# A change to a kernel

A Trainium2 kernel in raw Bass. Each change is traced through the code before it is run; then its result is given, and at the end why.

## The inputs

From the reference program:

~~~python
D_MODEL = 1024
BATCH = 1
SEQ = 256
DEPTH = 2
GRID_W = 64
CTX_LEN = 256
N_MIXERS = 4
Q_BLOCK = 128
CHUNK = 64
ROPE_THETA = 10000.0
NORM_EPS = 1e-6
N_MOD = 9
D_FF = 2816
DIFF_HEADS = 8
DIFF_HEAD_DIM = D_MODEL // DIFF_HEADS // 2
RET_HEADS = 4
RET_KEY_DIM = D_MODEL // RET_HEADS
RET_VAL_DIM = 2 * D_MODEL // RET_HEADS
HGRN_EXPAND = 128
HGRN_HEADS = D_MODEL // HGRN_EXPAND
HGRN_KEY_DIM = HGRN_EXPAND
HGRN_VAL_DIM = D_MODEL // HGRN_HEADS
GQA_HEAD_DIM = 128
GQA_Q_HEADS = D_MODEL // GQA_HEAD_DIM
GQA_KV_HEADS = 2
GQA_GROUP = GQA_Q_HEADS // GQA_KV_HEADS
kernel_name = "hybrid_interleaved_diffusion_trunk"
_drawn_inputs = setup_inputs
def setup_inputs(seed: int = 0) -> dict:
    key = jax.random.key(seed)
    ks = jax.random.split(key, 32)
    D, F = D_MODEL, D_FF
    cnt = [len(range(m, DEPTH, N_MIXERS)) for m in range(N_MIXERS)]
    nA, nB, nC, nD = cnt
    def nrm(i, shape, scale):
        return jax.random.normal(ks[i], shape, jnp.float32) * scale
    gqa_in = D + 2 * GQA_KV_HEADS * GQA_HEAD_DIM
    return {
        "x": nrm(0, (BATCH, SEQ, D), 1.0),
        "c": nrm(1, (BATCH, D), 1.0),
        "ctx": nrm(2, (BATCH, CTX_LEN, D), 1.0),
        "c_ctx": nrm(3, (D,), 1.0),
        "mod_w": nrm(4, (DEPTH, D, N_MOD * D), 0.5 * D ** -0.5),
        "mod_b": nrm(5, (DEPTH, N_MOD * D), 0.02),
        "ffn1_w13": nrm(6, (DEPTH, D, 2 * F), D ** -0.5),
        "ffn1_w2": nrm(7, (DEPTH, F, D), F ** -0.5),
        "ffn2_w13": nrm(8, (DEPTH, D, 2 * F), D ** -0.5),
        "ffn2_w2": nrm(9, (DEPTH, F, D), F ** -0.5),
        "diff_w_in": nrm(10, (nA, D, 3 * D), D ** -0.5),
        "diff_w_out": nrm(11, (nA, D, D), D ** -0.5),
        "diff_lambda": nrm(12, (nA, 4, DIFF_HEAD_DIM), 0.1),
        "diff_subln_g": 1.0 + nrm(13, (nA, 2 * DIFF_HEAD_DIM), 0.02),
        "ret_w_in": nrm(14, (nB, D, 6 * D), D ** -0.5),
        "ret_w_out": nrm(15, (nB, 2 * D, D), (2 * D) ** -0.5),
        "ret_decay_exp": 5.0 + jnp.arange(RET_HEADS, dtype=jnp.float32) + nrm(16, (nB, 2, RET_HEADS), 0.1),
        "hgrn_w_in": nrm(17, (nC, D, 5 * D), D ** -0.5),
        "hgrn_w_out": nrm(18, (nC, D, D), D ** -0.5),
        "hgrn_lb_logits": nrm(19, (DEPTH, D), 0.1),
        "hgrn_norm_g": 1.0 + nrm(20, (nC, HGRN_VAL_DIM), 0.02),
        "gqa_w_in": nrm(21, (nD, D, gqa_in), D ** -0.5),
        "gqa_w_out": nrm(22, (nD, D, D), D ** -0.5),
        "gqa_q_norm_g": 1.0 + nrm(23, (nD, GQA_HEAD_DIM), 0.02),
        "gqa_k_norm_g": 1.0 + nrm(24, (nD, GQA_HEAD_DIM), 0.02),
        "final_norm_g": 1.0 + nrm(25, (D,), 0.02),
    }
def setup_inputs(seed=0):
    import zlib
    import numpy as np
    out = dict(_drawn_inputs(seed))
    spreads = {}
    factors = {'diff_lambda': 3.766, 'diff_subln_g': 8.0, 'final_norm_g': 2.808}
    for name, (base, spread) in spreads.items():
        noise = np.random.default_rng([zlib.crc32(name.encode()), seed]).standard_normal(out[name].shape)
        drawn = base * np.exp(spread * noise) if base else spread * noise
        out[name] = __import__('jax').numpy.asarray(drawn.astype(out[name].dtype))
    for name, factor in factors.items():
        out[name] = (out[name] * factor).astype(out[name].dtype)
    return out
~~~

## The kernel

This version passes the check below. Parts that the changes do not touch are left out, as marked.

~~~python
from contextlib import ExitStack
import concourse.bass as bass
from concourse import mybir
import numpy as np
ALU = mybir.AluOpType
ACT = mybir.ActivationFunctionType
AX = mybir.AxisListType
F32 = mybir.dt.float32
F32R = mybir.dt.float32r
P = 128
D = 1024
DT = D // P
LAT = 256
# ... lines 14 to 76 left out
    def add(kind, q=0, s=0, sa=0, sb=0, n=0, x=0, u=0, **kw):
# ... lines 78 to 114 left out
    for before, ph in zip(phases, phases[1:]):
# ... lines 116 to 125 left out
def trunk(nc, tokens, columns, cond_rows, row_params, mod_start, mod_rows, f1_w13, f1_w2, f2_w13, f2_w2,
# ... lines 127 to 131 left out
    with ExitStack() as stack:
# ... lines 133 to 145 left out
        ones = sb("ones", [P, P])
# ... lines 147 to 159 left out
        later, earlier, twice = (modw[:, n * 2 * LAT:(n + 1) * 2 * LAT].rearrange("p (k t) -> p k t", k=2)
                                 for n in range(3))
# ... lines 162 to 187 left out
        start_sq = [part(TOK) for _ in range(DT)]
# ... lines 189 to 217 left out
        one_less, left, lgam, nlgam, corr = (cols(2 * RH) for _ in range(5))
        bias_f, bias_b = cols(2 * RH), cols(2 * RH)
        unit_raw = cols(8).rearrange("p (u t j) -> p u t j", u=2, t=2)
        pt = stack.enter_context(nc.psum_tensor("pt", [P, 8, TOK], F32))
        SUM, BC = 7, 6
# ... lines 223 to 298 left out
        def start_out(tile):
            return pt[:, (SUM, 4, 5)[start_made_order.index(tile) % 3], 0:2]
# ... lines 301 to 306 left out
        def raw_count(late, pair, s):
            if not late:
                return 2 * pair + s - 1
            return pair - late_pair + 1 + (2 * late_pair - 2 if s == 0 else 0)
# ... lines 311 to 314 left out
        def _(sp):
# ... lines 316 to 392 left out
        def _(pool):
            nc.gpsimd.memset(ones[:], 1.0).then_inc(ones_ready, 1)
# ... lines 395 to 454 left out
        def _(act):
# ... lines 456 to 458 left out
            def split(pair, s, rows=DT, late=False, pieces=(0, 1)):
                act.wait_ge(chunk_done, 2 * pair + s - 1)
                for p in pieces:
                    part_rows, k0 = halves_of(rows)[p], p * halves_of(rows)[0]
                    slot = raw_slot(late, s, p)
                    act.wait_ge(raw_landed[slot], 16 * raw_count(late, pair, s))
# ... lines 465 to 514 left out
            for n_ph, ph in enumerate(phases):
# ... lines 516 to 562 left out
                elif kind == "up":
                    def pair(i):
# ... lines 565 to 572 left out
                    pair(0)
                    with act.Fori(1, UP_PAIRS) as i:
                        pair(i)
# ... lines 576 to 674 left out
        def _(dve):
# ... lines 676 to 713 left out
            def norm_mean(at, blocks, bank):
                dve.wait_ge(sum_ready, at + 1)
                mean(var[:, blocks], pt[:, bank, 0:blocks.stop - blocks.start], D).then_inc(var_ready, 1)
# ... lines 717 to 794 left out
            def start_columns(d):
                if d < START_PE_SCALES:
                    dve.wait_ge(start_made, start_made_order.index(("scale", d)) + 1)
# ... lines 798 to 803 left out
                dve.wait_ge(start_made, start_made_order.index(("shift", d)) + 1)
# ... lines 805 to 814 left out
            for n_ph, ph in enumerate(phases):
# ... lines 816 to 910 left out
                elif kind == "up":
                    u0 = ph["unit"]
                    def pair(i, units, unit_first=False):
# ... lines 914 to 932 left out
                    pair(0, False, unit_first=ph["units"] > 0)
                    beside = 1 + ph["units"] // 2
                    if beside > 1:
                        with dve.Fori(1, beside) as i:
                            pair(i, True)
                        late_bias(u0 + ph["units"] - 1, 0)
                    if beside < UP_PAIRS:
                        with dve.Fori(beside, UP_PAIRS) as i:
                            pair(i, False)
# ... lines 942 to 973 left out
                elif kind in ("diff_v", "ret_v"):
# ... lines 975 to 990 left out
                    def rope(r, bank, tile, table):
                        cos, sin = table
                        dve.wait_ge(swapped, r + 1)
                        nc.vector.tensor_tensor(tmp[:, bank % 2, 0:LAT], pt[:, bank, 0:LAT], sin, ALU.mult).then_inc(rope_terms, 1)
                        nc.vector.tensor_tensor(tile, tile, cos, ALU.mult).then_inc(rope_terms, 1)
                        dve.wait_ge(rope_terms, 2 * r + 2)
                        nc.vector.tensor_tensor(tile, tile, tmp[:, bank % 2, 0:LAT], ALU.add).then_inc(roped, 1)
# ... lines 998 to 1014 left out
                elif kind == "diff_attn":
# ... lines 1016 to 1045 left out
                    def mean_o(h):
                        dve.wait_ge(o_summed, h + 1)
                        dve.wait_ge(mass_squared, h + 1)
                        nc.vector.scalar_tensor_tensor(hvar[:, TT * h:TT * (h + 1)], pt[:, SUM, 0:TT], 1.0 / P,
                                                       mass_eps[:, TT * (h % 2):TT * (h % 2 + 1)], ALU.mult,
                                                       ALU.add).then_inc(hvar_ready, 1)
                    def scale_o(h):
# ... lines 1053 to 1056 left out
                        nc.vector.scalar_tensor_tensor(tmp[:, 2 + h % 2, :], orawd[:, h, :], subg, pt[:, SUM, :],
# ... lines 1058 to 1072 left out
                elif kind == "ret_attn":
# ... lines 1074 to 1080 left out
                            decay_products(h)
                        dve.wait_ge(dec_done, 2 * h + 2)
                        dve.wait_ge(rscored, h + 1)
                        if h >= 2:
                            dve.wait_ge(rpv, h - 1)
                        nc.vector.scalar_tensor_tensor(aTr[:, h % 2].rearrange("p k t -> p (k t)"),
                                                       pt[:, 2 * (h % 2):2 * (h % 2) + 2, :].rearrange("p k t -> p (k t)"),
                                                       RK ** -0.5, dec[:, h % 2].rearrange("p k t -> p (k t)"),
                                                       ALU.mult, ALU.mult).then_inc(rprobs, 1)
                        if h:
                            copy_r(h - 1)
                    copy_r(RH - 1)
                    dve.wait_ge(rsummed, RH)
                    mean(hvar[:, 0:2 * RH], pt[:, SUM, 0:2 * RH], RV).then_inc(rvar, 1)
                    rest(2 * (q0 + 1), 0, late=late)
                    dve.wait_ge(rbcast, 1)
                    for h in range(RH):
                        nc.vector.tensor_tensor(orawr[:, 4 * h:4 * h + 4, :], orawr[:, 4 * h:4 * h + 4, :],
                                                pt[:, 4 + h:5 + h, 0:LAT].broadcast_to([P, 4, LAT]),
                                                ALU.mult).then_inc(rscaled, 1)
                elif kind == "ret_gate":
                    dve.wait_ge(rscaled, RH)
                    def gate_pair(i):
                        for s in range(2):
                            if not (isinstance(i, int) and s == 0):
                                rest(2 * (q0 + i + 1) + s, s, late=late)
                            for t in range(2):
                                dve.wait_ge(evac[s], 2 * (s0[s] + i) + t + 1)
                                dve.wait_ge(x_ready, ph["x"] + 4 * i + 2 * s + t - 1)
                                nc.vector.tensor_tensor(tmp[:, 2 + t, 0:LAT], tmp[:, t, 0:LAT],
                                                        row(orawr, 4 * i + 2 * s + t), ALU.mult).then_inc(gated, 1)
                            for t in range(2):
                                tile = 4 * i + 2 * s + t
                                dve.wait_ge(gate_hi, tile + 1)
                                nc.vector.tensor_tensor(row(ol, tile), tmp[:, 2 + t, 0:LAT], row(oh, tile).bitcast(F32),
                                                        ALU.subtract).then_inc(x_ready, 1)
                    gate_pair(0)
                    with dve.Fori(1, 4) as i:
                        gate_pair(i)
        @block.tensor
        def _(pe):
            def products(chunk, s, out_set, use, nk, hi, lo, T, start, stop, between=None, by_row=None):
                def one(t, k, parts):
                    a, b = start and k == 0, stop and k == nk - 1
                    cut = slice(t * P, (t + 1) * P)
                    bank = pt[:, 2 * out_set + t, 0:T]
                    if "hi" in parts:
                        if t == 0:
                            piece(chunk, k)
                        if a:
                            claim(out_set, use, t)
                    if "hi" in parts:
                        nc.tensor.matmul(bank, wh[:, s, k, cut], hi(k), start=a, stop=False)
                        nc.tensor.matmul(bank, wl[:, s, k, cut], hi(k), start=False, stop=False)
                    if "lo" in parts:
                        return nc.tensor.matmul(bank, wh[:, s, k, cut], lo(k), start=False, stop=b)
                if by_row:
                    for k in range(nk):
                        by_row[0](k)
                        one(0, k, ("hi",))
                        one(1, k, ("hi",))
                        by_row[1](k)
                        a = one(0, k, ("lo",))
                        b = one(1, k, ("lo",))
                    if stop:
                        a.then_inc(first_tile_done[out_set], 1)
                else:
                    for k in range(nk):
                        a = one(0, k, ("hi", "lo"))
                    if stop:
                        a.then_inc(first_tile_done[out_set], 1)
                    if between:
                        between()
                    for k in range(nk):
                        b = one(1, k, ("hi", "lo"))
                b.then_inc(chunk_done, 1)
            def claim(s, set_use, t):
                if not (isinstance(set_use, int) and set_use == 0):
                    pe.wait_ge(evac[s], 2 * set_use - 1 + t)
            def piece(chunk, k):
# ... lines 1161 to 1172 stand in the diff
                for s in range(2):
                    pe.wait_ge(lo_ready, 2 * (d // (DT // 2)) + s + 1)
                    if s == 0:
                        pe.wait_ge(x_hi_done, halves * (d + 1))
                    for t in range(2):
                        cut, bank = slice(t * P, (t + 1) * P), pt[:, 2 * s + t, :]
                        nc.tensor.matmul(bank, wh[:, s, d, cut], xh[:, d, :], start=(d == 0), stop=False)
                        nc.tensor.matmul(bank, wl[:, s, d, cut], xh[:, d, :], start=False, stop=False)
                pe.wait_ge(x_ready, d + 1)
                for s in range(2):
                    for t in range(2):
                        cut, bank = slice(t * P, (t + 1) * P), pt[:, 2 * s + t, :]
                        ins = nc.tensor.matmul(bank, wh[:, s, d, cut], xl[:, d, :], start=False, stop=(d == DT - 1))
                        if d == DT - 1:
                            ins.then_inc((first_tile_done[s], chunk_done)[t], 1)
            def x_tiles(T):
                return (lambda k: xh[:, k, 0:T]), (lambda k: xl[:, k, 0:T])
            def sum_r(h):
                pe.wait_ge(rsquared, h + 1)
                for b in range(2):
                    for e in range(4):
                        at = e * LAT + b * P
                        ins = nc.tensor.matmul(pt[:, SUM, 2 * h + b:2 * h + b + 1],
                                               tmp[:, at // TOK, at % TOK:at % TOK + P], ones[:, 0:1],
                                               start=(e == 0), stop=(e == 3))
                ins.then_inc(rsummed, 1)
            def spread_r():
                pe.wait_ge(rrstd, 1)
                pe.wait_ge(rcopied, RH)
                for h in range(RH):
                    for b in range(LAT // P):
                        column = hrstd[:, 2 * h + b:2 * h + b + 1]
                        ins = nc.tensor.matmul(pt[:, 4 + h, b * P:(b + 1) * P], column.broadcast_to([P, P]), ident,
                                               start=True, stop=True)
                ins.then_inc(rbcast, 1)
            def linear_pair(ph, i, T, beside=()):
                hi, lo = x_tiles(T)
                for s in range(2):
                    products(2 * (ph["q"] + i) + s, s, s, (ph["sa"], ph["sb"])[s] + i, DT, hi, lo, T, True, True,
                             beside[s] if s < len(beside) else None)
            def first_pair(ph, halves, second):
                norm = ph["before"]
                for half in halves:
                    cut = slice(half * LAT, (half + 1) * LAT)
                    for s in range(2):
                        for k in range(DT):
                            if half == 0:
                                piece(2 * ph["q"] + s, k)
                            pe.wait_ge(x_hi_done, norm["xh"] + half * DT + k + 1)
                            for t in range(2):
                                if half == 0 and k == 0:
                                    claim(s, (ph["sa"], ph["sb"])[s], t)
                                for w in (wh, wl):
                                    nc.tensor.matmul(pt[:, 2 * s + t, cut], w[:, s, k, t * P:(t + 1) * P], xh[:, k, cut],
                                                     start=(k == 0 and w is wh), stop=False)
                            pe.wait_ge((x_even, x_odd)[k % 2], norm["xp"] + half * DT // 2 + k // 2 + 1)
                            for t in range(2):
                                ins = nc.tensor.matmul(pt[:, 2 * s + t, cut], wh[:, s, k, t * P:(t + 1) * P], xl[:, k, cut],
                                                       start=False, stop=(k == DT - 1))
                                if half == halves[-1] and k == DT - 1:
                                    ins.then_inc((first_tile_done[s], chunk_done)[t], 1)
                            if second and half == 0 and s == 1 and k == 1:
                                half_sums(norm, 1)
                            if second and half == 0 and s == 1 and k == 4:
                                half_spread(norm, 1)
            def half_sums(norm, half):
                pe.wait_ge(unit_step, UNIT_STEPS * (norm["unit"] - START_UNITS))
                squares = [ssq]
                if norm.get("T") == TOK:
                    pe.wait_ge(sq_folded, norm["fold"] + 2 * (half + 1))
                else:
                    pe.wait_ge(sq_folded, norm["fold"] + 1)
                    pe.wait_ge(sq_ready, norm["sq"] + DT)
                    squares.append(tmp[:, (DT - 1) % 2, :])
                for b in range(LAT // P):
                    at = half * LAT + b * P
                    for e, sq in enumerate(squares):
                        ins = nc.tensor.matmul(pt[:, 4 + half, b:b + 1], sq[:, at:at + P], ones[:, 0:1], start=(e == 0),
                                               stop=(e == len(squares) - 1))
                ins.then_inc(sum_ready, 1)
            def half_spread(norm, half):
                pe.wait_ge(rstd_ready, norm["st"] + half + 1)
                for b in range(LAT // P):
                    at = half * LAT // P + b
                    ins = nc.tensor.matmul(pt[:, BC + half, b * P:(b + 1) * P], rstd[:, at:at + 1].broadcast_to([P, P]), ident,
                                           start=True, stop=True)
                ins.then_inc(bcast_ready, 1)
            def turn(dst, src):
# ... lines 1261 to 1270 stand in the diff
                if d == 0:
                    start_tile(("shift", 0))
                start_tile(("scale", d))
            pe.wait_ge(start_folded, DT - 1)
# ... lines 1275 to 1280 stand in the diff
                ins = nc.tensor.matmul(pt[:, BC, b * P:(b + 1) * P], rstd[:, b:b + 1].broadcast_to([P, P]), ident,
                                       start=True, stop=True)
            ins.then_inc(bcast_ready, 1)
            pe.wait_ge(cond_row_ready, 1)
            for d in range(DT):
                if d + 1 < DT:
                    pe.wait_ge(start_landed[d + 1], 32)
                    start_tile(("shift", d + 1))
                start_products(d)
            for ph in phases:
                kind, q0, s0, T = ph["kind"], ph["q"], (ph["sa"], ph["sb"]), ph.get("T")
                if kind == "final" or kind == "norm" and T == LAT:
                    half_sums(ph, 0)
                    half_spread(ph, 0)
                elif kind == "up":
                    if q0:
                        first_pair(ph, range(T // LAT), T == TOK)
                    with pe.Fori(1, UP_PAIRS) as i:
                        linear_pair(ph, i, T)
                elif kind in ("diff_qk", "ret_q", "ret_k", "ret_gate"):
                    count, T = {"diff_qk": (4, TOK), "ret_q": (2, LAT), "ret_k": (2, TOK), "ret_gate": (4, LAT)}[kind]
                    if kind == "diff_qk":
                        first_pair(ph, (0, 1), True)
                    if kind == "ret_q":
                        first_pair(ph, (0,), True)
                    if kind == "ret_k":
                        pe.wait_ge(x_even, ph["xp"])
                        pe.wait_ge(x_odd, ph["xp"])
                    if kind == "ret_gate":
                        linear_pair(ph, 0, T, [lambda: sum_r(RH - 1), spread_r])
                    with pe.Fori(0 if kind == "ret_k" else 1, count) as i:
                        linear_pair(ph, i, T)
                    if kind == "diff_qk":
                        pe.wait_ge(unit_step, UNIT_STEPS * (ph["unit"] + ph["units"] - START_UNITS))
                elif kind in ("diff_v", "ret_v"):
                    diff = kind == "diff_v"
                    per, count, base = (4, 2, 0) if diff else (2, 4, 16)
                    def natural_pair(i, first):
                        for s in range(2):
                            pe.wait_ge(lo_ready, 2 * (2 * (q0 + i) + s + 1))
                            claim(s, s0[s] + i, 1)
                            for e in range(per):
                                r = base + 2 * per * i + per * s + e
                                tile = row(qk, 8 * i + 4 * s + e) if diff else row((qr, kr)[s], 2 * i + e)
                                if not (first and per * s + e < 4):
                                    pe.wait_ge(roped, r - 3)
                                nc.tensor.matmul(pt[:, 4 + (per * s + e) % 4, 0:LAT], swap_d if diff else swap_r,
                                                 tile[:, 0:LAT], start=True, stop=True).then_inc(swapped, 1)
                            for n in range(TT):
                                at = pt[:, 2 * s + n // 2, (n % 2) * CW:(n % 2 + 1) * CW]
                                cut = slice(n * P, (n + 1) * P)
                                for k in range(DT):
                                    nc.tensor.matmul(at, xh[:, k, cut], wh[:, s, k, :], start=(k == 0), stop=False)
                                    nc.tensor.matmul(at, xh[:, k, cut], wl[:, s, k, :], start=False, stop=False)
                                    ins = nc.tensor.matmul(at, xl[:, k, cut], wh[:, s, k, :], start=False, stop=(k == DT - 1))
                                if n == 1:
                                    ins.then_inc(first_tile_done[s], 1)
                            ins.then_inc(chunk_done, 1)
                    natural_pair(0, True)
                    with pe.Fori(1, count) as i:
                        natural_pair(i, False)
                elif kind == "diff_attn":
                    def score(u, b):
                        h, g = u // 2, u % 2
                        nk, k0 = (TOK, 0) if g == 0 else (CTX, LAT)
                        if u:
                            pe.wait_ge(exped, 4 * (u - 1) + 2 * b + 2)
                        for j in range(2):
                            half = slice(j * DD, (j + 1) * DD)
                            ins = nc.tensor.matmul(pt[:, 2 * b + j, 0:nk],
                                                   qk[half, h, g * LAT + b * P:g * LAT + (b + 1) * P],
                                                   qk[half, DH + h, k0:k0 + nk], start=True, stop=True)
                        ins.then_inc(scored, 1)
                    def turn_probs(u, b):
                        k0 = 0 if u % 2 == 0 else TT // 2
                        pe.wait_ge(mixed, 2 * u + b + 1)
                        if u or b:
                            pe.wait_ge(probs_ready, 2 * u + b)
                        for k in range(k0, TT):
                            ins = turn(pt[:, 4, k * P:(k + 1) * P], ex(u, b)[:, 0, (k - k0) * P:(k - k0 + 1) * P])
# ... lines 1361 to 1371 left out
                    def sum_head(h):
# ... lines 1373 to 1375 left out
                        for b in range(TT):
                            ins = nc.tensor.matmul(pt[:, SUM, b:b + 1], tmp[:, h % 2, b * P:(b + 1) * P],
                                                   ones[:, 0:1], start=True, stop=True)
# ... lines 1379 to 1382 left out
                    def spread_head(h):
                        pe.wait_ge(hrstd_ready, h + 1)
                        for b in range(TT):
                            column = hrstd[:, TT * h + b:TT * h + b + 1]
                            ins = nc.tensor.matmul(pt[:, SUM, b * P:(b + 1) * P], column.broadcast_to([P, P]), ident,
# ... lines 1388 to 1430 left out
                elif kind == "down":
# ... lines 1432 to 1449 left out
                    if ph["split"]:
                        norm = phases[phases.index(ph) + 1]
                        passes = last_group(ph)
                        halves = [half for _, _, half in passes]
                        first_end = len(passes) - 1 - halves[::-1].index(0)
                        sums_at, spread_at = {4: ((0, 3), (1, 3)), 1: ((0, 4), (1, 2))}[nc_]
                        for i, (m, e, half) in enumerate(passes):
                            cut = slice(half * LAT, (half + 1) * LAT)
                            first, final = half not in halves[:i], half not in halves[i + 1:]
                            fresh = all(m != before for before, _, _ in passes[:i])
                            spent = all(m != after for after, _, _ in passes[i + 1:])
                            for t in range(2):
                                if first:
                                    claim(half, s0[half] + 2 - half, t)
                                bank = pt[:, 2 * half + t, 0:LAT]
                                for k in range(ph["rows"][e]):
# ... lines 1466 to 1468 left out
                                    nc.tensor.matmul(bank, wh[:, m % 2, k, w_cut], hi(kk)[:, cut], start=(first and k == 0), stop=False)
                                    nc.tensor.matmul(bank, wl[:, m % 2, k, w_cut], hi(kk)[:, cut], start=False, stop=False)
                                    ins = nc.tensor.matmul(bank, wh[:, m % 2, k, w_cut], lo(kk)[:, cut], start=False,
# ... lines 1472 to 1490 left out
    both = np.concatenate([a["x"][0], a["ctx"][0]])
# ... lines 1492 to 1520 left out
~~~

## The check

Each version is built for the chip and then run in the instruction-level simulator with its race detector on. The run must end, and the outputs must be finite and agree with the reference within bounds. A version can fail by a data race, a semaphore race, a deadlock, NaN or inf, wrong values, a read of memory that it has not written, or a refusal by the build. The simulator fills memory that was never written with NaN and refuses most reads of bytes that still belong to an earlier tile.

## Change 1, to the kernel above

~~~diff
--- before.py
+++ after.py
@@ -1161,12 +1161,18 @@
                 for p, row0 in enumerate((0, halves_of(DT)[0])):
                     if k == row0:
                         pe.wait_ge(lo_ready, 2 * chunk + p + 1)
+            def keep_busy(n, bank=5):
+                pair = ones[:].bitcast(mybir.dt.bfloat16)
+                for _ in range(n):
+                    nc.tensor.matmul(pt[:, bank, LAT:2 * LAT], pair[:, 0:P], pair, start=True, stop=True)
             def start_tile(tile):
                 if start_made_order.index(tile) >= 3:
                     pe.wait_ge(start_cols, start_read(start_made_order[start_made_order.index(tile) - 3]))
                 for k in range(DT):
                     ins = nc.tensor.matmul(start_out(tile), start_w[tile][:, k, :], cond[:, k, :],
                                            start=(k == 0), stop=(k == DT - 1))
+                    if k % 2 == 0:
+                        keep_busy(1, (SUM, 4, 5)[(start_made_order.index(tile) + 1) % 3])
                 ins.then_inc(start_made, 1)
             def start_products(d):
                 halves = TOK // LAT
@@ -1261,10 +1267,12 @@
                 n = src.shape[0]
                 return nc.tensor.transpose(dst, src, ident[0:n, 0:n])
             pe.wait_ge(ones_ready, 1)
+            keep_busy(12)
             pe.wait_ge(cond_landed, 16)
             for n in range(4):
                 ins = nc.tensor.matmul(pt[:, n, :], ones[0:1, :], cond_one[:, n * TOK:(n + 1) * TOK], start=True, stop=True)
             ins.then_inc(cond_spread, 1)
+            keep_busy(4)
             pe.wait_ge(cond_ready, 1)
             for d in range(START_PE_SCALES):
                 pe.wait_ge(start_landed[d], 32)
@@ -1275,6 +1283,7 @@
             for b in range(TT):
                 ins = nc.tensor.matmul(pt[:, BC, b:b + 1], start_sq[0][:, b * P:(b + 1) * P], ones[:, 0:1], start=True, stop=True)
             ins.then_inc(sum_ready, 1)
+            keep_busy(8)
             pe.wait_ge(keep_landed, 16)
             pe.wait_ge(rstd_ready, 1)
             for b in range(TT):
~~~

### Trace

1. Hunks in order.
 - Hunk 1a adds `keep_busy(n, bank=5)`: bf16 matmuls with both operands from `ones`, output `pt[:, bank, LAT:2 * LAT]`, `start=True, stop=True`, no semaphore.
 - Hunk 1b: in `start_tile`, after k = 0, 2, 4, 6, one filler goes to bank `(SUM, 4, 5)[(index + 1) % 3]`.
 - Hunk 2: `keep_busy(12)` after the `ones_ready` wait, and `keep_busy(4)` after the `cond_spread` increment, both in bank 5.
 - Hunk 3: `keep_busy(8)` in bank 5 after the `sum_ready` increment.

2. Are the operands legal? `ones` is [128, 128] F32, so its bf16 view is [128, 256]. The stationary operand `pair[:, 0:P]` has 128 columns and the moving operand has 256. The output has 256 fp32 columns, 256..511, which is 1024 bytes inside one 2 KiB bank. Both operands are bf16 and start at partition 0. The fp32 word 1.0 splits into bf16 0 and 1, so sums are finite. Nothing here offends a stated rule.

3. Are the `ones` bytes written before the first filler? The pool engine does `memset(ones[:], 1.0).then_inc(ones_ready, 1)`, and `pe.wait_ge(ones_ready, 1)` precedes `keep_busy(12)`. That read is ordered.

4. Does a filler's `start=True` break an open sum? It clears the written bits of its whole bank. Tile index i accumulates in bank `(7, 4, 5)[i % 3]`; its filler goes to `(i + 1) % 3`. For i = 0: sum in 7, filler in 4. For i = 1: sum in 4, filler in 5. For i = 2: sum in 5, filler in 7. The two never coincide, so the open sum keeps its bits. A finished tile's data in columns 0:2 stays too, since only bits are cleared. Values are preserved on this account.

5. Who still reads the filler's bank? Because (i + 1) % 3 = (i - 2) % 3, the filler of tile i enters the bank of tile i - 2. Vector's `start_columns` waits on `start_made` for the scale and shift tiles; the result location is `start_out(tile)`, columns 0:2. The protection on TensorE is `if start_made_order.index(tile) >= 3: pe.wait_ge(start_cols, start_read(...index - 3))`, which waits for the read of tile i - 3.

6. First trips by hand. Calls go ("shift", 0), ("scale", 0), then any further scales. Index 0 fills bank 7 columns 0:2 and index 1 fills bank 4. At index 2 the `>= 3` test is false, so there is no `start_cols` wait. If it is ("scale", 1), the only printed wait is `start_landed[1]`, a load. Its fillers write bank 7, columns 256:512, while Vector may be consuming shift 0 from that bank. At index 3 the wait for index 0 also covers index 1, since `start_columns(0)` reads scale 0 before shift 0, so the filler in bank 4 is ordered. At index 4 it covers index 1, while the filler lands in bank 5, that of index 2. The old code wrote only its own bank, whose previous tenant was exactly i - 3.

7. Do disjoint columns close this? The Trainium skill's PSUM page says that a TensorE write and a VectorE read collide on the same bank and quadrant even when their columns are disjoint. Both accesses span all 128 partitions, so all four quadrants are shared. The columns `LAT:2 * LAT` do not save it.

8. The later loop. `start_products(d)` waits `x_ready` for d + 1 before tile shift d + 2. If that tile's normalization used its columns, the read of shift d is over before the filler. This later stretch plausibly closes, though the reading lines are left out. It does not reach back to index 2.

9. `keep_busy(4)` follows matmuls into banks 0 to 3 and precedes all start tiles, so bank 5 has no reader; it is safe, as is `keep_busy(12)`. `keep_busy(8)` comes after the scale tiles; the sum being read sits in `BC` = 6. If index 2 is already made, its bank 5 read is covered only by a wait at index 5, so this call may be exposed similarly. The value of `START_PE_SCALES` is left out.

10. No semaphore gains an increment or loses a wait, so counts and progress are unchanged. The remaining fault is the unordered bank sharing of step 6, starting with index 2 on bank 7. Lines 798 to 803 and 805 to 814, with the exact Vector reads, are omitted, which leaves some doubt, as does whether the detector works by bank. The forecast is a PSUM bank conflict reported as a data race.

Verdict before the run: it fails with a data race (chance of passing: 30 in 100).

### Result

The version failed with a data race.

~~~text
PsumBankConflict: PSUM bank conflict (core 0): PE WRITE(pt) and the earlier DVE READ(pt) both use PSUM bank 7, partitions 0-31, and nothing orders them: the earlier instruction is DVE instruction #10 and engine PE is only synchronized with DVE instructions through #8.
Prior Instruction I-3171 : DVE TensorScalarPtr wait:S[start_made]>=1 out=[dt.float32@modT_set:[[288, 128], [1, 2]]] in=[dt.float32@pt_set+3584:[[4096, 128], [1, 2]], dt.float32@cols_in_set:[[169, 128], [1, 1]]] op0=AluOpType.add reverse0=False op1=AluOpType.bypass reverse1=False apply_transpose=False is_tensor_scalar_addr=False is_scalar_tensor_tensor=False is_tensor_tensor_scan=False negate_second_output=False  update:S[start_cols]++1
Current Instruction I-5854 :  PE Matmult out=[dt.float32@pt_set+3840:[[4096, 128], [1, 256]]] in=[dt.bfloat16@ones_set:[[256, 128], [1, 256]], dt.bfloat16@ones_set:[[256, 128], [1, 128]]] start_tensor_calc=True stop_tensor_calc=True tile_size=(128, 128) tile_position=(0, 0) 
~~~

## Trying a fix

Step 6 found it: I-5854 is an index-2 filler writing bank 7, and I-3171 is DVE instruction #10 reading shift 0 there after start_made >= 1; PE knows DVE only through #8. Step 9's keep_busy(8) in bank 5 likely has the same slip and is mended too.

~~~diff
--- before.py
+++ after.py
@@ -1169,9 +1169,8 @@
                 if start_made_order.index(tile) >= 3:
                     pe.wait_ge(start_cols, start_read(start_made_order[start_made_order.index(tile) - 3]))
+                keep_busy(DT // 2, (SUM, 4, 5)[start_made_order.index(tile) % 3])
                 for k in range(DT):
                     ins = nc.tensor.matmul(start_out(tile), start_w[tile][:, k, :], cond[:, k, :],
                                            start=(k == 0), stop=(k == DT - 1))
-                    if k % 2 == 0:
-                        keep_busy(1, (SUM, 4, 5)[(start_made_order.index(tile) + 1) % 3])
                 ins.then_inc(start_made, 1)
             def start_products(d):
@@ -1280,9 +1279,9 @@
                     start_tile(("shift", 0))
                 start_tile(("scale", d))
+            keep_busy(8, BC)
             pe.wait_ge(start_folded, DT - 1)
             for b in range(TT):
                 ins = nc.tensor.matmul(pt[:, BC, b:b + 1], start_sq[0][:, b * P:(b + 1) * P], ones[:, 0:1], start=True, stop=True)
             ins.then_inc(sum_ready, 1)
-            keep_busy(8)
             pe.wait_ge(keep_landed, 16)
             pe.wait_ge(rstd_ready, 1)
~~~

Each tile's four fillers now enter its own bank after the wait for tile i - 3 and before its sum opens, so neither a reader nor an open sum meets them. The eight move to BC ahead of the sum whose reader waits for sum_ready. No wait or count changes, so deadlock is unlikely. The remaining risk is an unprinted earlier use of bank 6, or another fault that the stopped run hid. Chance of passing: 88 in 100.

The patched version passed the check.

The run confirms the forecast; the patched version was not run on a chip. Moving the tile fillers cures the fault without a new wait, though "after the wait for tile i - 3" is untrue for indices 0 to 2, which have none. It gives up fillers between the sum's matmuls and those after `sum_ready`. "likely has the same slip" guessed at left-out lines, and the need for that second move is not proven.

## Why change 1 failed

The rule is from the Trainium skill's PSUM page: a TensorE write and a VectorE read of one bank and quadrant collide even on disjoint columns. Before the change, each start tile wrote only its own bank, and from index 3 on the wait for tile i - 3 covered that bank's last reader.

If the two overlap in time on a chip, the run completes with status 1004 and the colliding read mostly gets wrong data (not run).

The trace in hindsight. The forecast was right. Steps 5 to 7 decided it: bank 7, index 2, the missing wait, and the page's rule on disjoint columns; the message bears out the bank and the missing order. Two steps are incomplete. Step 8 skips ("shift", 1), which is issued before `start_products(0)` and so before any printed `x_ready` wait. Step 9 suspects `keep_busy(8)` in bank 5 but does not mention `pe.wait_ge(start_folded, DT - 1)` in front of it, which may already order the bank's reader; who increments that semaphore is left out. The failing run stopped at a later filler, with no report at that call, and the patched version has that call in `BC`, so neither run shows a conflict there. Steps 8 and 9 rest on left-out lines, among them the value of `START_PE_SCALES`. The finding holds whether index 2 is ("scale", 1) or not.

To carry over. When filler matmuls are added to a rotation of PSUM banks, check that the existing waits order the filler after the last reader of the bank it writes, not just after that of the bank the real sum writes. Count an unordered VectorE or ScalarE access in other columns of that bank as a conflict when it shares a quadrant with the filler.
